# A change to a kernel

A Trainium2 kernel in Tile for eight cores. Each change is traced through the code before it is run; then its result is given, and at the end why.

## The inputs

From the reference program:

~~~python
D_MODEL = 1024
BATCH = 1
SEQ = 1024
DEPTH = 1
MIX_WIDTH = D_MODEL
POOL_WIDTH = MIX_WIDTH // 2
POOL_WINDOWS = (2, 4, 8, 16)
N_POOL_GROUPS = len(POOL_WINDOWS)
POOL_GROUP_DIM = POOL_WIDTH // N_POOL_GROUPS
ATTN_WIDTH = MIX_WIDTH - POOL_WIDTH
HEAD_DIM = 64
N_Q_HEADS = ATTN_WIDTH // HEAD_DIM
N_KV_HEADS = 2
GQA_GROUP = N_Q_HEADS // N_KV_HEADS
WINDOW = 128
BLOCK = 128
N_BUCKETS = 32
MAX_EXACT = N_BUCKETS // 2
MAX_DISTANCE = 128
IN_WIDTH = POOL_WIDTH + N_Q_HEADS * HEAD_DIM + 2 * N_KV_HEADS * HEAD_DIM
D_FF = -(-(8 * D_MODEL) // (3 * 256)) * 256
EPS = 1e-6
NEG_INF = -1e30
kernel_name = "hybrid_pool_swa_sink_t5bias_block"
_drawn_inputs = setup_float32
def setup_float32(seed: int = 0) -> dict:
    key = jax.random.key(0)
    ks = jax.random.split(key, 16)
    f32 = jnp.float32
    def w(k, shape, fan_in):
        return jax.random.normal(k, shape, f32) * (fan_in ** -0.5)
    def gain(k, shape):
        return 1.0 + 0.05 * jax.random.normal(k, shape, f32)
    return {
        "x": jax.random.normal(ks[0], (BATCH, SEQ, D_MODEL), f32),
        "g_pre_mix": gain(ks[1], (DEPTH, D_MODEL)),
        "w_in": w(ks[2], (DEPTH, D_MODEL, IN_WIDTH), D_MODEL),
        "w_pool": w(ks[3], (DEPTH, N_POOL_GROUPS, POOL_GROUP_DIM, POOL_GROUP_DIM), POOL_GROUP_DIM),
        "pool_scale": 1.0 + 0.1 * jax.random.normal(ks[4], (DEPTH, POOL_WIDTH), f32),
        "rel_bias": 0.5 * jax.random.normal(ks[5], (N_BUCKETS, N_Q_HEADS), f32),
        "sinks": 0.5 * jax.random.normal(ks[6], (DEPTH, N_Q_HEADS), f32),
        "w_out": w(ks[7], (DEPTH, MIX_WIDTH, D_MODEL), MIX_WIDTH),
        "g_post_mix": gain(ks[8], (DEPTH, D_MODEL)),
        "g_pre_ffn": gain(ks[9], (DEPTH, D_MODEL)),
        "w_gate": w(ks[10], (DEPTH, D_MODEL, D_FF), D_MODEL),
        "w_up": w(ks[11], (DEPTH, D_MODEL, D_FF), D_MODEL),
        "w_down": w(ks[12], (DEPTH, D_FF, D_MODEL), D_FF),
        "g_post_ffn": gain(ks[13], (DEPTH, D_MODEL)),
    }
def setup_float32(seed=0):
    import zlib
    import numpy as np
    out = dict(_drawn_inputs(seed))
    spreads = {}
    factors = {'sinks': 8.0}
    for name, (base, spread) in spreads.items():
        noise = np.random.default_rng([zlib.crc32(name.encode()), seed]).standard_normal(out[name].shape)
        drawn = base * np.exp(spread * noise) if base else spread * noise
        out[name] = __import__('jax').numpy.asarray(drawn.astype(out[name].dtype))
    for name, factor in factors.items():
        out[name] = (out[name] * factor).astype(out[name].dtype)
    return out
def setup_inputs():
    return {k: jnp.asarray(v).astype(jnp.bfloat16) for k, v in setup_float32(0).items()}
~~~

## The kernel

This version passes the check below. Lines that stand in the diff are not repeated here, as marked.

~~~python
import math
import ml_dtypes
import numpy as np
import concourse.bass as bass
import concourse.tile as tile
from concourse import mybir
from concourse.libnrt import (
    PhysicalAddress,
    get_dma_mask_from_physical,
    logical_to_physical_core_id,
)
BF = mybir.dt.bfloat16
F32 = mybir.dt.float32
ALU = mybir.AluOpType
ACTF = mybir.ActivationFunctionType
ET = mybir.EngineType
NEG = -1e30
EPS = 1e-6
NF = 11
def input_shard_spec():
    return {
        "w_gate": (None, None, "hbm"),
        "w_up": (None, None, "hbm"),
# ... lines 24 to 75 stand in the diff
        base = arm.logical - rank
        for tgt, o, i in plan(rank):
            phys = logical_to_physical_core_id(base + tgt, arm.node_id_4)
            pa = PhysicalAddress.from_phys(phys)
            mask = get_dma_mask_from_physical(arm.pa.phys, phys)
            cc.remote_dma(o, i, remote_sem=sem, pid=pa.pnc, routing_id=pa.rid,
                          dma_engine_mask=mask)
        if acquire is not None:
            total = 0
            if rank == 0:
                for r in range(8):
                    ps = logical_to_physical_core_id(base + r, arm.node_id_4)
# ... lines 88 to 94 stand in the diff
        return pp.tile([128, 512], F32, name=nm, tag="ps")
    def after(ins_, on):
        tc.add_manual_dep(
            ins_.ins, on.ins.name,
            mybir.DependencyInfo(mybir.DependencyClass.Sync, mybir.DependencyReason.DATA),
            reason="paced load")
    rxm = sb.tile([128, 2, 1024], BF, name="rxm")
    rxf = sb.tile([128, 2, 1024], BF, name="rxf")
    gat = sb.tile([128, 2, 4, 1024], BF, name="gat")
    ids = sb.tile([128, 2, 128], BF, name="ids")
    xt = sb.tile([128, 3, 1024], BF, name="xt")
    wkd = sb.tile([128, 8, 2, 64], BF, name="wkd")
    wv = sb.tile([128, 8, 64], BF, name="wv")
    wq = sb.tile([128, 8, 256], BF, name="wq")
# ... lines 109 to 116 stand in the diff
    pscb = sb.tile([128, 2], BF, name="pscb")
    wpl = sb.tile([128, 2, 128], BF, name="wpl")
    gpm = sb.tile([128, 1024], BF, name="gpm")
    gpf = sb.tile([128, 1024], BF, name="gpf")
    wg = sb.tile([128, 8, 1408], BF, name="wg")
    wup = sb.tile([128, 8, 1408], BF, name="wup")
    wdn = sb.tile([128, NF, 1024], BF, name="wdn")
    wgv = ins["w_gate"][0].rearrange("(c p) n -> p c n", p=128)
    wuv = ins["w_up"][0].rearrange("(c p) n -> p c n", p=128)
# ... lines 126 to 132 stand in the diff
    s_tp, s_sp = s_pid % 2, s_pid // 2
    row0 = nc.sync.snap(s_sp * 256)
# ... lines 135 to 141 stand in the diff
        nc.gpsimd.dma_start(out=wkd[:, :, j, :], in_=win[:, :, bass.ds(p_tp * 64 + 1024, 64)])
# ... lines 143 to 154 stand in the diff
        load(wout[:, 2 * j:2 * j + 2, :],
# ... lines 156 to 166 stand in the diff
            b = min(a + 2, NF)
# ... lines 168 to 202 stand in the diff
    def rstd_of(ms, nm):
        v = wk.tile([128, 1], F32, name=f"v_{nm}", tag="v_rstd", bufs=4)
        r = wk.tile([128, 1], F32, name=f"r_{nm}", tag="r_rstd", bufs=4)
        if len(ms) == 2:
            nc.vector.scalar_tensor_tensor(v[:], ms[0], EPS, ms[1], ALU.add, ALU.add)
        else:
# ... lines 209 to 219 stand in the diff
        return diag
    def tp_pe(src, diag, nm):
        res = []
        for hb in range(2):
            ps = bank(f"tp_{nm}{hb}")
            for c in range(4):
                k = hb * 4 + c
                nc.tensor.matmul(ps[:, c * 128:(c + 1) * 128],
                                 lhsT=src[:, k * 128:(k + 1) * 128], rhs=diag[:],
                                 start=True, stop=True)
            res.append(ps)
        return res
    def tp_ev(res, gsel, dst):
        nc.vector.tensor_tensor(
            dst[:, 0:4, :], res[0][:].rearrange("p (c n) -> p c n", c=4),
            gk[:, gsel, 0:4].unsqueeze(2).to_broadcast([128, 4, 128]), ALU.mult)
        for c in range(4):
            nc.scalar.activation(dst[:, 4 + c, :], res[1][:, c * 128:(c + 1) * 128],
                                 ACTF.Copy, scale=gkf[:, gsel, 4 + c:5 + c])
    hT = sb.tile([128, 8, 384], BF, name="hT")
# ... lines 240 to 246 stand in the diff
    def proj_q(b):
        r0 = 128 + b * 128
        qps = bank(f"qps{b}")
        for hp in range(2):
            for k in range(8):
                nc.tensor.matmul(qps[:, hp * 128:(hp + 1) * 128],
                                 lhsT=wq[:, k, hp * 128:(hp + 1) * 128],
                                 rhs=hT[:, k, r0:r0 + 128], start=(k == 0), stop=(k == 7))
        nc.vector.tensor_scalar_mul(qT[:, :, b * 128:(b + 1) * 128],
                                    qps[:, 0:256].rearrange("p (a n) -> p a n", a=2), 0.125)
    def proj_k(b):
        c0, c1 = (0, 256) if b == 0 else (256, 384)
        kps = bank(f"kps{b}")
        for k in range(8):
            nc.tensor.matmul(kps[:, 0:c1 - c0],
                             lhsT=wkd[:, k, :, :].rearrange("p a n -> p (a n)"),
                             rhs=hT[:, k, c0:c1], start=(k == 0), stop=(k == 7))
        nc.scalar.copy(kT[:, c0:c1], kps[:, 0:c1 - c0])
    def proj_v(b):
        blks = (0, 1) if b == 0 else (2,)
        vps = bank(f"vps{b}")
        for i, t in enumerate(blks):
            for k in range(8):
                nc.tensor.matmul(vps[:, i * 128:(i + 1) * 128].rearrange("p (a n) -> p a n", a=2),
# ... lines 271 to 289 stand in the diff
            for hp in range(2):
                nc.tensor.matmul(res[par][:, hp * 256:(hp + 1) * 256],
                                 lhsT=qT[par * 64:(par + 1) * 64, hp, b * 128:(b + 1) * 128],
# ... lines 293 to 331 stand in the diff
    def attn_pv(b, PT):
        o = bank(f"o{b}")
        for kb in range(2):
            nc.tensor.matmul(o[:], lhsT=vd[:, b + kb, :],
                             rhs=PT[:, kb, :, :].rearrange("p h n -> p (h n)"),
                             start=(kb == 0), stop=(kb == 1))
        ov = o[:].rearrange("p (a h n) -> p a h n", a=2, h=2)
# ... lines 339 to 368 stand in the diff
            nc.tensor.matmul(mp[:, s * 128:(s + 1) * 128], lhsT=wpl[:, s, :], rhs=dT[:, s, :],
                             start=True, stop=True)
        for s in range(2):
            nc.scalar.activation(mixT[:, s, b * 128:(b + 1) * 128], mp[:, s * 128:(s + 1) * 128],
                                 ACTF.Copy, scale=psc[:, s:s + 1])
    msend = sb.tile([128, 2, 1024], BF, name="msend")
    fsend = sb.tile([128, 2, 1024], BF, name="fsend")
    x2b = sb.tile([128, 2, 1024], BF, name="x2b")
    h2T = sb.tile([128, 2, 8, 128], BF, name="h2T")
    aT = sb.tile([128, 2, NF, 128], BF, name="aT")
# ... lines 379 to 397 stand in the diff
                s = slice(hf * 512, (hf + 1) * 512)
# ... lines 399 to 404 stand in the diff
                nc.tensor.matmul(sm[hf][:], lhsT=ident, rhs=rx[:, b, s], start=False, stop=True)
# ... lines 406 to 422 stand in the diff
            nf = min(2, NF - f0)
            ps = pp.tile([128, 2, 2, 128], F32, name=f"gu{b}{f0}", tag="ps")
            for gu, w in ((0, wg), (1, wup)):
                for j in range(nf):
                    for k in range(8):
                        nc.tensor.matmul(ps[:, gu, j, :],
                                         lhsT=w[:, k, (f0 + j) * 128:(f0 + j + 1) * 128],
                                         rhs=h2T[:, b, k, :], start=(k == 0), stop=(k == 7))
            sg = wk.tile([128, 2, 128], F32, name=f"sg{b}{f0}", tag="sg", bufs=3)
            nc.scalar.activation(sg[:, 0:nf, :], ps[:, 0, 0:nf, :], ACTF.Silu)
            nc.vector.tensor_tensor(aT[:, b, f0:f0 + nf, :], sg[:, 0:nf, :], ps[:, 1, 0:nf, :], ALU.mult)
    def ffn_down(b):
        fp = [bank(f"fp{b}{i}") for i in range(2)]
        for hf in range(2):
            s = slice(hf * 512, (hf + 1) * 512)
            for f in range(NF):
                nc.tensor.matmul(fp[hf][:], lhsT=aT[:, b, f, :], rhs=wdn[:, f, s],
                                 start=(f == 0), stop=(f == NF - 1))
            if hf == 0:
                nc.scalar.copy(fsend[:, b, s], fp[hf][:])
            else:
                nc.vector.tensor_copy(fsend[:, b, s], fp[hf][:])
            sem = cc.sems[2 + 2 * b + hf]
            _send(tc, cc, lambda r: [(r ^ 1, rxf[:, b, s], fsend[:, b, s])], sem)
            cc.wait_inc(sem, 16, acquire=[rxf[:, b, s]])
# ... lines 448 to 513 stand in the diff
        ffn_up(1, 6, NF)
        f1 = ffn_down(1)
        fin(1, f1)
~~~

## The check

Each version is built for the chip and then run in the instruction-level simulator with its race detector on. The run must end, and the outputs must be finite and agree with the reference within bounds. A version can fail by a data race, a semaphore race, a deadlock, NaN or inf, wrong values, a read of memory that it has not written, or a refusal by the build. The simulator fills memory that was never written with NaN and refuses most reads of bytes that still belong to an earlier tile. Tile gives a tile its slot at its first write; tiles of one tag take their slots in the order in which the code first writes them, while other ready work may be reordered; a deadlock over slots is found when the kernel is built.

## Change 1, to the kernel above

~~~diff
--- before.py
+++ after.py
@@ -24,52 +24,53 @@
         "w_down": (None, "hbm", None),
     }
 def _bucket_onehot():
-    onehot = np.zeros((32, 384), np.float32)
-    mask = np.full((8, 384), NEG, np.float32)
-    for j in range(128, 256):
-        n = 255 - j
+    onehot = np.zeros((32, 128), np.float32)
+    for n in range(128):
         if n < 16:
             b = n
         else:
             b = min(16 + int(math.log(n / 16.0) / math.log(8.0) * 16.0), 31)
-        onehot[b, j] = 1.0
-        mask[:, j] = 0.0
-    return onehot.astype(ml_dtypes.bfloat16), mask
+        onehot[b, 127 - n] = 1.0
+    return onehot.astype(ml_dtypes.bfloat16)
 def _core_table():
     t = np.zeros((8, 128, 40), np.float32)
     for r in range(8):
+        t[r, :, 3] = NEG if r // 2 == 0 else 3e38
+    return t
+def _band_table():
+    t = np.zeros((8, 128, 2, 2, 2, 128), np.float32)
+    n = np.arange(128)
+    for r in range(8):
         sp, tp = r // 2, r % 2
-        w = [(2, 4), (8, 16)][tp]
-        t[r, :, 0] = float(tp)
-        t[r, :, 1] = 1.0 / w[0]
-        t[r, :, 2] = 1.0 / w[1]
-        t[r, :, 3] = 0.0 if sp == 0 else 1.0
-        for s in range(2):
-            for i in range(16):
-                c = w[s] / min(i + 1, w[s]) if sp == 0 else 1.0
-                t[r, :, 4 + s * 16 + i] = c
-    return t
+        for blk in range(2):
+            first = sp == 0 and blk == 0
+            for s in range(2):
+                w = [(2, 4), (8, 16)][tp][s]
+                cnt = np.minimum(n + 1, w) if first else np.full(128, w)
+                lag = n[None, :] - n[:, None]
+                cur = ((lag >= 0) & (lag < w)) / cnt[None, :] - (lag == 0)
+                prev = np.zeros((128, 128)) if first else ((lag + 128) < w) / cnt[None, :]
+                t[r, :, blk, s, 0, :] = prev
+                t[r, :, blk, s, 1, :] = cur
+    return t.astype(ml_dtypes.bfloat16)
 def kernel(tc, ins, outs):
     nc = tc.nc
     out = outs[0]
-    x = ins["x"]
-    w_in = ins["w_in"]
-    onehot_np, mask_np = _bucket_onehot()
-    c_onehot = nc.inline_tensor(onehot_np, name="c_onehot")
-    c_mask = nc.inline_tensor(mask_np, name="c_mask")
+    c_onehot = nc.inline_tensor(_bucket_onehot(), name="c_onehot")
     c_core = nc.inline_tensor(_core_table(), name="c_core")
+    c_band = nc.inline_tensor(_band_table(), name="c_band")
     c_id = nc.inline_tensor(
         np.stack([np.eye(128), np.eye(128)[::-1]], 1).astype(ml_dtypes.bfloat16),
         name="c_id",
     )
-    d_rb = nc.dram_tensor("d_rb", [8, 768], BF)
+    d_rb = nc.dram_tensor("d_rb", [8, 384], BF)
     with (
         tc.sbuf_pool(name="sb", bufs=1) as sb,
         tc.sbuf_pool(name="wk", bufs=2) as wk,
         tc.psum_pool(name="pp", bufs=8) as pp,
         tc.manual_schedule(),
     ):
-        _kernel(tc, nc, ins, out, sb, wk, pp, c_onehot, c_mask, c_core, c_id, d_rb)
+        _kernel(tc, nc, ins, out, sb, wk, pp, c_onehot, c_core, c_band, c_id, d_rb)
 def _send(tc, cc, plan, sem, acquire=None):
     for arm in tc.SwitchCoreId([ET.Pool], n=512):
         rank = arm.logical % 8
@@ -88,7 +89,7 @@
                     total += bin(get_dma_mask_from_physical(ps, arm.pa.phys)).count("1")
             if total:
                 cc.wait_inc(sem, total, acquire=[acquire])
-def _kernel(tc, nc, ins, out, sb, wk, pp, c_onehot, c_mask, c_core, c_id, d_rb):
+def _kernel(tc, nc, ins, out, sb, wk, pp, c_onehot, c_core, c_band, c_id, d_rb):
     x2d = ins["x"][0]
     win = ins["w_in"][0].rearrange("(c p) n -> p c n", p=128)
     def bank(nm):
@@ -109,8 +110,7 @@
     wu = sb.tile([128, 8, 256], BF, name="wu")
     wout = sb.tile([128, 4, 1024], BF, name="wout")
     relb = sb.tile([32, 8], BF, name="relb")
-    oneh = sb.tile([32, 384], BF, name="oneh")
-    mskr = sb.tile([8, 384], F32, name="mskr")
+    oneh = sb.tile([32, 128], BF, name="oneh")
     gk = sb.tile([128, 2, 8], BF, name="gk")
     ct = sb.tile([128, 40], F32, name="ct")
     snk = sb.tile([128, 4], BF, name="snk")
@@ -126,7 +126,6 @@
     wdv = ins["w_down"][0].rearrange("(c p) n -> p c n", p=128)
     nc.scalar.dma_start(out=relb[:], in_=ins["rel_bias"][:, :])
     nc.scalar.dma_start(out=oneh[:], in_=c_onehot[:])
-    nc.scalar.dma_start(out=mskr[:], in_=c_mask[:])
     nc.scalar.dma_start(out=ids[:], in_=c_id[:])
     nc.scalar.dma_start(out=gk[:, 0, :], in_=ins["g_pre_mix"][0].rearrange("(c p) -> p c", p=128))
     s_pid = nc.sync.partition_id()
@@ -135,7 +134,6 @@
     rowh = nc.sync.snap((s_sp * 256 + 896) % 1024)
     nc.sync.dma_start(out=xt[:, 1, :], in_=x2d[bass.ds(row0, 128), :])
     nc.sync.dma_start(out=xt[:, 0, :], in_=x2d[bass.ds(rowh, 128), :])
-    nc.sync.dma_start(out=wq[:], in_=win[:, :, bass.ds(s_tp * 256 + 512, 256)])
     p_pid = nc.gpsimd.partition_id()
     p_tp = p_pid % 2
     for j in range(2):
@@ -143,12 +141,30 @@
     nc.gpsimd.dma_start(out=wv[:], in_=win[:, :, bass.ds(p_tp * 64 + 1152, 64)])
     nc.gpsimd.dma_start(out=snk[:], in_=ins["sinks"][:, bass.ds(p_tp * 4, 4)].to_broadcast([128, 4]))
     nc.gpsimd.dma_start(out=ct[:], in_=c_core[bass.ds(p_pid, 1), :, :].rearrange("o p n -> (o p) n"))
-    last = [nc.sync.dma_start(out=xt[:, 2, :], in_=x2d[bass.ds(row0 + 128, 128), :])]
+    mhalf = sb.tile([128, 1], F32, name="mhalf")
+    nc.vector.memset(mhalf[:], -0.5)
+    ident, anti = ids[:, 0, :], ids[:, 1, :]
+    warm = sb.tile([128, 1], F32, name="warm")
+    nc.scalar.activation(warm[:], mhalf[:], ACTF.Exp)
+    rps = bank("rps")
+    nc.tensor.matmul(rps[0:8, 0:128], lhsT=relb[:], rhs=oneh[:], start=True, stop=True)
+    rb = sb.tile([8, 384], BF, name="rb")
+    nc.vector.memset(rb[:, 0:128], NEG)
+    nc.vector.memset(rb[:, 256:384], NEG)
+    nc.vector.tensor_copy(rb[:, 128:256], rps[0:8, 0:128])
+    nc.sync.dma_start(out=d_rb[:], in_=rb[:])
+    last = [nc.sync.dma_start(out=wq[:], in_=win[:, :, bass.ds(s_tp * 256 + 512, 256)]),
+            nc.sync.dma_start(out=xt[:, 2, :], in_=x2d[bass.ds(row0 + 128, 128), :])]
+    bias0 = sb.tile([128, 4, 128], BF, name="bias0")
+    bias1 = sb.tile([128, 4, 256], BF, name="bias1")
+    hoff = nc.sync.snap(s_tp * (4 * 384))
+    nc.sync.dma_start(out=bias1[:], in_=bass.AP(d_rb[:].tensor, hoff, [[1, 128], [384, 4], [1, 256]]))
     def load(o, i):
         d = nc.sync.dma_start(out=o, in_=i)
         if len(last) >= 3:
             after(d, last[-3])
         last.append(d)
+        return d
     load(wu[:], win[:, :, bass.ds(s_tp * 256, 256)])
     wo = ins["w_out"][0]
     for j in range(2):
@@ -156,11 +172,12 @@
              wo[bass.ds(s_tp * 256 + 512 * j, 256), :].rearrange("(c p) n -> p c n", p=128))
     load(gpm[:], ins["g_post_mix"][:, :].to_broadcast([128, 1024]))
     ffn_cols = [(a, a + 256 if a < 1280 else 1408) for a in range(0, 1408, 256)]
-    load(wg[:, :, 0:256], wgv[:, :, 0:256])
-    load(wup[:, :, 0:256], wuv[:, :, 0:256])
+    for a, b in ffn_cols[:2]:
+        load(wg[:, :, a:b], wgv[:, :, a:b])
+        load(wup[:, :, a:b], wuv[:, :, a:b])
     def ffn_loads(dep):
         n0 = len(last)
-        for a, b in ffn_cols[1:]:
+        for a, b in ffn_cols[2:]:
             load(wg[:, :, a:b], wgv[:, :, a:b])
             load(wup[:, :, a:b], wuv[:, :, a:b])
         for a in range(0, NF, 2):
@@ -168,35 +185,16 @@
             load(wdn[:, a:b, :], wdv[:, a:b, :])
         load(gpf[:], ins["g_post_ffn"][:, :].to_broadcast([128, 1024]))
         after(last[n0], dep)
-    mhalf = sb.tile([128, 1], F32, name="mhalf")
-    nc.vector.memset(mhalf[:], -0.5)
-    nc.vector.memset(gat[:], 0.0)
-    ident, anti = ids[:, 0, :], ids[:, 1, :]
-    warm = sb.tile([128, 1], F32, name="warm")
-    nc.scalar.activation(warm[:], mhalf[:], ACTF.Exp)
-    rps = bank("rps")
-    nc.tensor.matmul(rps[0:8, 0:384], lhsT=relb[:], rhs=oneh[:], start=True, stop=True)
-    rb = sb.tile([8, 768], BF, name="rb")
-    nc.vector.memset(rb[:, 384:768], NEG)
-    nc.vector.tensor_tensor(rb[:, 0:384], rps[0:8, 0:384], mskr[:], ALU.add)
-    nc.gpsimd.dma_start(out=d_rb[:], in_=rb[:])
     gkf = sb.tile([128, 2, 8], F32, name="gkf")
-    nc.vector.tensor_copy(gkf[:, 0, :], gk[:, 0, :])
-    bias = [sb.tile([128, 4, 256], BF, name=f"bias{b}") for b in range(2)]
-    hoff = nc.gpsimd.snap(p_tp * (4 * 768))
-    moff = nc.gpsimd.snap(p_tp * (4 * 768) + (p_pid < 2) * 384)
-    dt_ = d_rb[:].tensor
-    def skew(off, n):
-        return bass.AP(dt_, off, [[1, 128], [768, 4], [1, n]])
-    def bias_loads():
-        nc.gpsimd.dma_start(out=bias[0][:, :, 0:128], in_=skew(moff, 128))
-        nc.gpsimd.dma_start(out=bias[0][:, :, 128:256], in_=skew(hoff + 128, 128))
+    band = sb.tile([128, 2, 2, 2, 128], BF, name="band")
+    def late_loads():
+        nc.gpsimd.dma_start(
+            out=band[:], in_=c_band[bass.ds(p_pid, 1)].rearrange("o p b s k n -> (o p) b s k n"))
         nc.gpsimd.dma_start(
             out=pscb[:],
             in_=ins["pool_scale"][0].rearrange("(g p) -> p g", p=128)[:, bass.ds(p_tp * 2, 2)])
         nc.gpsimd.dma_start(
             out=wpl[:], in_=ins["w_pool"][0].rearrange("g c d -> c g d")[:, bass.ds(p_tp * 2, 2), :])
-        nc.gpsimd.dma_start(out=bias[1][:], in_=skew(hoff, 256))
         nc.gpsimd.dma_start(out=gk[:, 1, :], in_=ins["g_pre_ffn"][0].rearrange("(c p) -> p c", p=128))
     nsnk = sb.tile([128, 4], F32, name="nsnk")
     psc = sb.tile([128, 2], F32, name="psc")
@@ -209,11 +207,18 @@
             nc.vector.tensor_scalar_add(v[:], ms[0], EPS)
         nc.gpsimd.tensor_tensor(r[:], v[:], mhalf[:], ALU.pow)
         return r
-    def sumsq(ap, n, nm):
-        junk = wk.tile([128, n], BF, name=f"j_{nm}", tag=f"junk{n}")
-        ms = wk.tile([128, 1], F32, name=f"ms_{nm}", tag="ms", bufs=6)
-        nc.scalar.activation(junk[:], ap, ACTF.Square, scale=1.0 / 32.0, accum_out=ms[:])
+    def sumsq(ap, n, nm, eng="act"):
+        junk = wk.tile([128, n], BF, name=f"j_{nm}", tag=f"junk_{eng}{n}")
+        ms = wk.tile([128, 1], F32, name=f"ms_{nm}", tag="ms", bufs=8)
+        if eng == "act":
+            nc.scalar.activation(junk[:], ap, ACTF.Square, scale=1.0 / 32.0, accum_out=ms[:])
+        else:
+            nc.vector.scalar_tensor_tensor(junk[:], ap, 1.0 / 1024.0, ap, ALU.mult, ALU.mult,
+                                           accum_out=ms[:])
         return ms
+    def xnorm(t):
+        ms = [sumsq(xt[:, t, 0:512], 512, f"xa{t}"), sumsq(xt[:, t, 512:1024], 512, f"xb{t}", "dve")]
+        return rstd_of([ms[0][:], ms[1][:]], f"x{t}")
     def mkdiag(r, nm):
         diag = wk.tile([128, 128], BF, name=f"dg_{nm}", tag="diag")
         nc.vector.tensor_scalar_mul(diag[:], ident, r[:])
@@ -240,7 +245,7 @@
     kT = sb.tile([128, 384], BF, name="kT")
     vd = sb.tile([128, 3, 128], BF, name="vd")
     qT = sb.tile([128, 2, 256], BF, name="qT")
-    uT = sb.tile([128, 2, 272], F32, name="uT")
+    uN = sb.tile([128, 3, 256], BF, name="uN")
     mixT = sb.tile([128, 4, 256], BF, name="mixT")
     def hslice(t):
         return hT[:, :, t * 128:(t + 1) * 128]
@@ -271,19 +276,31 @@
                                  lhsT=hT[:, k, t * 128:(t + 1) * 128],
                                  rhs=wv[:, k, :].unsqueeze(1).to_broadcast([128, 2, 64]),
                                  start=(k == 0), stop=(k == 7))
-        t0, n = blks[0], len(blks)
+        return vps
+    def v_ev(b, vps):
+        t0, n = (0, 2) if b == 0 else (2, 1)
         nc.vector.tensor_copy(vd[:, t0:t0 + n, :],
                               vps[:, 0:n * 128].rearrange("p (a n) -> p a n", a=n))
-    def proj_u(b):
-        c0, n, d0 = (112, 144, 0) if b == 0 else (256, 128, 144)
-        ups = bank(f"ups{b}")
+    def proj_u(blks):
+        ups = bank(f"ups{blks[0]}")
+        for i, t in enumerate(blks):
+            for k in range(8):
+                nc.tensor.matmul(ups[:, i * 256:(i + 1) * 256], lhsT=hT[:, k, t * 128:(t + 1) * 128],
+                                 rhs=wu[:, k, :], start=(k == 0), stop=(k == 7))
+        return ups
+    def u_ev(blks, ups):
+        for i, t in enumerate(blks):
+            nc.vector.tensor_copy(uN[:, t, :], ups[:, i * 256:(i + 1) * 256])
+    def band_mm(b):
+        bp = bank(f"bp{b}")
         for s in range(2):
-            for k in range(8):
-                nc.tensor.matmul(ups[:, s * n:(s + 1) * n], lhsT=wu[:, k, s * 128:(s + 1) * 128],
-                                 rhs=hT[:, k, c0:c0 + n], start=(k == 0), stop=(k == 7))
-        nc.vector.tensor_copy(uT[:, :, d0:d0 + n], ups[:, 0:2 * n].rearrange("p (a n) -> p a n", a=2))
-        if b == 0:
-            nc.vector.tensor_scalar_mul(uT[:, :, 0:16], uT[:, :, 0:16], ct[:, 3:4])
+            for kind in range(2):
+                nc.tensor.matmul(bp[:, s * 128:(s + 1) * 128],
+                                 lhsT=uN[:, b + kind, s * 128:(s + 1) * 128],
+                                 rhs=band[:, b, s, kind, :], start=(kind == 0), stop=(kind == 1))
+        dT = wk.tile([128, 2, 128], BF, name=f"dT{b}", tag="dT")
+        nc.vector.tensor_copy(dT[:], bp[:, 0:256].rearrange("p (s n) -> p s n", s=2))
+        return dT
     def scores(b):
         res = [bank(f"sps{b}{par}") for par in range(2)]
         for par in range(2):
@@ -293,39 +310,53 @@
                                  rhs=kT[par * 64:(par + 1) * 64, b * 128:b * 128 + 256],
                                  start=(hp == 0), stop=False)
         for par in range(2):
-            nc.tensor.matmul(res[par][:].rearrange("p (a n) -> p a n", a=2), lhsT=anti,
-                             rhs=bias[b][:, par::2, :], start=False, stop=True)
+            v = res[par][:].rearrange("p (a n) -> p a n", a=2)
+            if b == 0:
+                nc.tensor.matmul(v[:, :, 0:128], lhsT=anti, rhs=bias0[:, par::2, :],
+                                 start=False, stop=False)
+                nc.tensor.matmul(v[:, :, 128:256], lhsT=anti, rhs=bias1[:, par::2, 128:256],
+                                 start=False, stop=True)
+            else:
+                nc.tensor.matmul(v, lhsT=anti, rhs=bias1[:, par::2, :], start=False, stop=True)
         return res
-    def softmax(b, S):
-        P = wk.tile([128, 4, 256], BF, name=f"P{b}", tag="P")
-        m = wk.tile([128, 2, 2], F32, name=f"m{b}", tag="m")
-        nm = wk.tile([128, 2, 2], F32, name=f"nm{b}", tag="nm")
-        es = wk.tile([128, 2, 4], F32, name=f"es{b}", tag="es")
-        rs = wk.tile([128, 4], F32, name=f"rs{b}", tag="rs")
-        nsv = nsnk[:].rearrange("p (h a) -> p a h", a=2)
-        for par in range(2):
-            sl = S[par][:].rearrange("p (a n) -> p a n", a=2)
-            nc.vector.reduce_max(m[:, par, :], sl, axis=mybir.AxisListType.X)
-            nc.vector.scalar_tensor_tensor(nm[:, par, :], m[:, par, :], -1.0, nsv[:, par, :],
-                                           ALU.mult, ALU.min)
-            for hp in range(2):
-                nc.scalar.activation(P[:, 2 * par + hp, :], S[par][:, hp * 256:(hp + 1) * 256],
-                                     ACTF.Exp, bias=nm[:, par, hp:hp + 1],
-                                     accum_out=rs[:, 2 * par + hp:2 * par + hp + 1])
-        nc.vector.tensor_sub(es[:, 0, :].rearrange("p (a h) -> p a h", a=2), nm[:], nsv)
-        nc.scalar.activation(es[:, 1, :], es[:, 0, :], ACTF.Exp)
-        return P, es, rs
-    def softmax_fin(P, es, rs):
+    nsv = nsnk[:].rearrange("p (h a) -> p a h", a=2)
+    class SM:
+        pass
+    def sm_new(b, S):
+        o = SM()
+        o.b, o.S = b, S
+        o.P = wk.tile([128, 4, 256], BF, name=f"P{b}", tag="P")
+        o.m = wk.tile([128, 2, 2], F32, name=f"m{b}", tag="m")
+        o.nm = wk.tile([128, 2, 2], F32, name=f"nm{b}", tag="nm")
+        o.es = wk.tile([128, 2, 4], F32, name=f"es{b}", tag="es")
+        o.rs = wk.tile([128, 4], F32, name=f"rs{b}", tag="rs")
+        return o
+    def sm_max(o, par):
+        sl = o.S[par][:].rearrange("p (a n) -> p a n", a=2)
+        nc.vector.reduce_max(o.m[:, par, :], sl, axis=mybir.AxisListType.X)
+        nc.vector.scalar_tensor_tensor(o.nm[:, par, :], o.m[:, par, :], -1.0, nsv[:, par, :],
+                                       ALU.mult, ALU.min)
+        if par == 1:
+            nc.vector.tensor_sub(o.es[:, 0, :].rearrange("p (a h) -> p a h", a=2), o.nm[:], nsv)
+    def sm_exp(o, par):
+        for hp in range(2):
+            nc.scalar.activation(o.P[:, 2 * par + hp, :], o.S[par][:, hp * 256:(hp + 1) * 256],
+                                 ACTF.Exp, bias=o.nm[:, par, hp:hp + 1],
+                                 accum_out=o.rs[:, 2 * par + hp:2 * par + hp + 1])
+        if par == 1:
+            nc.scalar.activation(o.es[:, 1, :], o.es[:, 0, :], ACTF.Exp)
+    def sm_fin(o):
+        P, es, rs = o.P, o.es, o.rs
         nc.vector.tensor_add(rs[:], rs[:], es[:, 1, :])
         nc.vector.reciprocal(rs[:], rs[:])
         for i in range(4):
             nc.vector.tensor_scalar_mul(P[:, i, :], P[:, i, :], rs[:, i:i + 1])
     def attn_pt(b, P):
-        PT = wk.tile([128, 2, 4, 128], BF, name=f"PT{b}", tag="PT")
         pt = pp.tile([128, 4, 2, 128], BF, name=f"ptp{b}", tag="ps")
         for i in range(4):
             for kb in range(2):
                 nc.tensor.transpose(pt[:, i, kb, :], P[:, i, kb * 128:(kb + 1) * 128], ident)
+        PT = wk.tile([128, 2, 4, 128], BF, name=f"PT{b}", tag="PT")
         nc.vector.tensor_copy(PT[:, :, 0:2, :].rearrange("p k h n -> p h k n"), pt[:, 0:2, :, :])
         nc.scalar.copy(PT[:, :, 2:4, :].rearrange("p k h n -> p h k n"), pt[:, 2:4, :, :])
         return PT
@@ -339,30 +370,6 @@
         bs = slice(b * 128, (b + 1) * 128)
         nc.scalar.copy(mixT[0:64, 2:4, bs], ov[0:64, 0, :, :])
         nc.vector.tensor_copy(mixT[64:128, 2:4, bs], ov[64:128, 1, :, :])
-    def pool_pre(b):
-        U = uT[:, :, b * 128:b * 128 + 144]
-        al = ct[:, 0:1]
-        s2 = wk.tile([128, 2, 144], F32, name=f"s2{b}", tag="s2")
-        s4 = wk.tile([128, 2, 144], F32, name=f"s4{b}", tag="s4")
-        s8 = wk.tile([128, 2, 144], F32, name=f"s8{b}", tag="s8")
-        dT = wk.tile([128, 2, 128], BF, name=f"dT{b}", tag="dT")
-        nc.vector.tensor_add(s2[:, :, 1:144], U[:, :, 1:144], U[:, :, 0:143])
-        nc.vector.tensor_add(s4[:, 1, 3:144], s2[:, 1, 3:144], s2[:, 1, 1:142])
-        nc.vector.scalar_tensor_tensor(s4[:, 0, 12:144], s2[:, 0, 10:142], al, s2[:, 0, 12:144],
-                                       ALU.mult, ALU.add)
-        nc.vector.scalar_tensor_tensor(s8[:, 0, 16:144], s4[:, 0, 12:140], al, s4[:, 0, 16:144],
-                                       ALU.mult, ALU.add)
-        nc.vector.scalar_tensor_tensor(s8[:, 1, 8:144], s4[:, 1, 4:140], al, s4[:, 1, 8:144],
-                                       ALU.mult, ALU.add)
-        nc.vector.scalar_tensor_tensor(s2[:, 1, 16:144], s8[:, 1, 8:136], al, s8[:, 1, 16:144],
-                                       ALU.mult, ALU.add)
-        fin = [s8[:, 0, :], s2[:, 1, :]]
-        for s in range(2):
-            if b == 0:
-                nc.vector.tensor_mul(fin[s][:, 16:32], fin[s][:, 16:32], ct[:, 4 + 16 * s:20 + 16 * s])
-            nc.vector.scalar_tensor_tensor(dT[:, s, :], fin[s][:, 16:144], ct[:, 1 + s:2 + s],
-                                           U[:, s, 16:144], ALU.mult, ALU.subtract)
-        return dT
     def pool_mm(b, dT):
         mp = bank(f"mp{b}")
         for s in range(2):
@@ -379,19 +386,22 @@
     outb = sb.tile([128, 2, 1024], BF, name="outb")
     def outproj(b):
         mx = [bank(f"mx{b}{i}") for i in range(2)]
-        for kc in range(4):
+        for i, kc in enumerate((0, 1, 2, 3)):
             for hf in range(2):
                 nc.tensor.matmul(mx[hf][:], lhsT=mixT[:, kc, b * 128:(b + 1) * 128],
                                  rhs=wout[:, kc, hf * 512:(hf + 1) * 512],
-                                 start=(kc == 0), stop=(kc == 3))
+                                 start=(i == 0), stop=(i == 3))
         nc.scalar.copy(msend[:, b, 0:512], mx[0][:])
         e = nc.vector.tensor_copy(msend[:, b, 512:1024], mx[1][:])
         _send(tc, cc, lambda r: [(r ^ 1, rxm[:, b, :], msend[:, b, :])], cc.sems[b])
         cc.wait_inc(cc.sems[b], 16, acquire=[rxm[:, b, :]])
         return mx, e
-    def post(b, ps, own, rx, g, res, dst, nm, on_pe=True):
-        fg = wk.tile([128, 1024], F32, name=f"fg_{nm}", tag="fg_post", bufs=2)
-        ms = []
+    class Post:
+        pass
+    def post_sum(b, ps, own, rx, g, nm, on_pe=True):
+        o = Post()
+        o.nm, o.b = nm, b
+        o.fg = wk.tile([128, 1024], F32, name=f"fg_{nm}", tag="fg_post", bufs=2)
         if on_pe:
             sm = [bank(f"sum_{nm}{i}") for i in range(2)]
             for hf in range(2):
@@ -399,6 +409,7 @@
                 nc.tensor.matmul(sm[hf][:], lhsT=ident, rhs=own[:, b, s], start=True, stop=False)
         else:
             sm = [wk.tile([128, 512], F32, name=f"sum_{nm}{i}", tag="sum_post") for i in range(2)]
+        ms = []
         for hf in range(2):
             s = slice(hf * 512, (hf + 1) * 512)
             if on_pe:
@@ -406,17 +417,23 @@
             else:
                 nc.vector.tensor_tensor(sm[hf][:], ps[hf][:], rx[:, b, s], ALU.add)
             ms.append(sumsq(sm[hf][:], 512, f"{nm}{hf}"))
-            nc.vector.tensor_tensor(fg[:, s], sm[hf][:], g[:, s], ALU.mult)
-        r = rstd_of([ms[0][:], ms[1][:]], nm)
+            nc.vector.tensor_tensor(o.fg[:, s], sm[hf][:], g[:, s], ALU.mult)
+        o.r = rstd_of([ms[0][:], ms[1][:]], nm)
+        return o
+    def post_res(o, res, dst):
         for hf in range(2):
             s = slice(hf * 512, (hf + 1) * 512)
-            nc.vector.scalar_tensor_tensor(dst[:, b, s], fg[:, s], r[:], res[:, s], ALU.mult, ALU.add)
-    def mid_a(b, mx):
-        post(b, mx, msend, rxm, gpm, xt[:, 1 + b, :], x2b, f"m{b}")
-        ms = [sumsq(x2b[:, b, i * 512:(i + 1) * 512], 512, f"y{b}{i}") for i in range(2)]
+            nc.vector.scalar_tensor_tensor(dst[:, o.b, s], o.fg[:, s], o.r[:], res[:, s],
+                                           ALU.mult, ALU.add)
+    def mid_sum(b, mx):
+        return post_sum(b, mx, msend, rxm, gpm, f"m{b}")
+    def mid_res(b, o):
+        post_res(o, xt[:, 1 + b, :], x2b)
+        ms = [sumsq(x2b[:, b, 0:512], 512, f"y{b}0"),
+              sumsq(x2b[:, b, 512:1024], 512, f"y{b}1", "dve")]
         r = rstd_of([ms[0][:], ms[1][:]], f"y{b}")
         return mkdiag(r, f"y{b}")
-    def mid_b(b, dg):
+    def mid_tp(b, dg):
         tp_ev(tp_pe(x2b[:, b, :], dg, f"y{b}"), 1, h2T[:, b, :, :])
     def ffn_up(b, lo, hi):
         for f0 in range(lo, hi, 2):
@@ -448,66 +465,84 @@
         return fp
     outv = out[0].rearrange("(s b p) d -> p b s d", b=2, p=128)
     def fin(b, fp):
-        post(b, fp, fsend, rxf, gpf, x2b[:, b, :], outb, f"o{b}", on_pe=(b == 1))
+        o = post_sum(b, fp, fsend, rxf, gpf, f"o{b}", on_pe=(b == 1))
+        post_res(o, x2b[:, b, :], outb)
         def plan(r):
             sp, tp = r // 2, r % 2
             s = slice(tp * 512, (tp + 1) * 512)
             return [(0, gat[:, b, sp, s], outb[:, b, s])]
         _send(tc, cc, plan, cc.sems[6 + b], acquire=gat[:, b, :, :])
         nc.sync.dma_start(out=outv[:, b], in_=gat[:, b, :, :])
+    r1 = xnorm(1)
+    d1 = mkdiag(r1, "x1")
+    t1 = tp_pe(xt[:, 1, :], d1, "x1")
+    r0 = xnorm(0)
+    tp_ev(t1, 0, hslice(1))
+    d0 = mkdiag(r0, "x0")
+    t0 = tp_pe(xt[:, 0, :], d0, "x0")
+    tp_ev(t0, 0, hslice(0))
+    r2 = xnorm(2)
+    nc.vector.tensor_scalar_mul(nsnk[:], snk[:], -1.0)
+    nc.vector.tensor_scalar_min(bias0[:], bias1[:, :, 0:128], ct[:, 3:4])
+    late_loads()
+    nc.gpsimd.memset(gat[:].bitcast(F32), 0.0)
     with tc.collective(
         replica_groups=[list(range(8))],
         shared_outs=[rxm[:], rxf[:], gat[:]],
         sems=8,
     ) as cc:
-        r1 = rstd_of([sumsq(xt[:, 1, :], 1024, "x1")[:]], "x1")
-        d1 = mkdiag(r1, "x1")
-        r0 = rstd_of([sumsq(xt[:, 0, :], 1024, "x0")[:]], "x0")
-        d0 = mkdiag(r0, "x0")
-        bias_loads()
-        t1 = tp_pe(xt[:, 1, :], d1, "x1")
-        tp_ev(t1, 0, hslice(1))
-        t0 = tp_pe(xt[:, 0, :], d0, "x0")
-        tp_ev(t0, 0, hslice(0))
-        nc.vector.tensor_scalar_mul(nsnk[:], snk[:], -1.0)
         proj_q(0)
         proj_k(0)
-        r2 = rstd_of([sumsq(xt[:, 2, :], 1024, "x2")[:]], "x2")
         S0 = scores(0)
+        s0 = sm_new(0, S0)
+        sm_max(s0, 0)
+        sm_exp(s0, 0)
+        sm_max(s0, 1)
+        sm_exp(s0, 1)
+        v0 = proj_v(0)
+        v_ev(0, v0)
+        u0 = proj_u((0, 1))
+        sm_fin(s0)
         d2 = mkdiag(r2, "x2")
-        sm0 = softmax(0, S0)
-        proj_v(0)
-        proj_u(0)
+        u_ev((0, 1), u0)
         t2 = tp_pe(xt[:, 2, :], d2, "x2")
-        softmax_fin(*sm0)
-        dT0 = pool_pre(0)
+        PT0 = attn_pt(0, s0.P)
+        dT0 = band_mm(0)
         nc.vector.tensor_copy(psc[:], pscb[:])
+        attn_pv(0, PT0)
+        pool_mm(0, dT0)
         nc.vector.tensor_copy(gkf[:, 1, :], gk[:, 1, :])
-        pool_mm(0, dT0)
-        PT0 = attn_pt(0, sm0[0])
         tp_ev(t2, 0, hslice(2))
-        attn_pv(0, PT0)
+        m0, e0 = outproj(0)
+        ffn_loads(e0)
         proj_q(1)
         proj_k(1)
-        m0, e0 = outproj(0)
-        ffn_loads(e0)
         S1 = scores(1)
-        sm1 = softmax(1, S1)
+        s1 = sm_new(1, S1)
+        sm_max(s1, 0)
+        p0 = mid_sum(0, m0)
+        sm_exp(s1, 0)
+        sm_max(s1, 1)
+        v1 = proj_v(1)
+        u1 = proj_u((2,))
+        dy0 = mid_res(0, p0)
+        sm_exp(s1, 1)
         nc.scalar.activation(warm[:], mhalf[:], ACTF.Silu)
-        proj_v(1)
-        proj_u(1)
-        softmax_fin(*sm1)
-        dT1 = pool_pre(1)
-        dy0 = mid_a(0, m0)
+        v_ev(1, v1)
+        u_ev((2,), u1)
+        sm_fin(s1)
+        mid_tp(0, dy0)
+        PT1 = attn_pt(1, s1.P)
+        dT1 = band_mm(1)
+        attn_pv(1, PT1)
         pool_mm(1, dT1)
-        PT1 = attn_pt(1, sm1[0])
-        attn_pv(1, PT1)
-        mid_b(0, dy0)
+        ffn_up(0, 0, 2)
         m1, e1 = outproj(1)
-        ffn_up(0, 0, 6)
-        dy1 = mid_a(1, m1)
-        ffn_up(0, 6, NF)
-        mid_b(1, dy1)
+        ffn_up(0, 2, 8)
+        p1 = mid_sum(1, m1)
+        dy1 = mid_res(1, p1)
+        ffn_up(0, 8, NF)
+        mid_tp(1, dy1)
         f0 = ffn_down(0)
         ffn_up(1, 0, 6)
         fin(0, f0)
~~~

### Trace

1. The hunks in order.
   - Tables: `_bucket_onehot` shrinks to [32,128] and the mask goes. `_core_table` keeps only column 3. `_band_table` is new, [8,128,2,2,2,128] bf16. `d_rb` becomes [8,384].
   - `_kernel` head: `oneh` is [32,128], `mskr` goes, and the `wq` load moves behind the `d_rb` write.
   - Bias build: `rps`, `rb` and the `d_rb` store move up, the store now on sync. `bias1` is loaded by a skewed access pattern, and `bias0` is declared.
   - Loads: two column blocks of `wg`/`wup` go first, and `ffn_loads` starts from `ffn_cols[2:]`.
   - Setup block: the memset of `gat`, the old bias code and `nc.vector.tensor_copy(gkf[:, 0, :], gk[:, 0, :])` are removed. `band` and `late_loads` are added.
   - `sumsq` gains a DVE form with tags `junk_act512` and `junk_dve512`, and `ms` has 8 buffers. `xnorm` is new.
   - Pooling: `uT` becomes `uN` [128,3,256], and `band_mm` replaces `pool_pre`. `proj_v` and `proj_u` return their bank.
   - `scores` has two bias matmuls for b == 0. Softmax is split into `sm_*`, and `post` is split in two.
   - Main order: normalisation of tiles 1 and 0 happens before the collective, and the rest is reordered.

2. Bias table. Is the diagonal still right? The old row put distance n at j = 255 - n. The new one-hot puts it at 127 - n and copies into `rb[:, 128:256]`, so again 255 - n. For n = 0 that is 255, for n = 127 it is 128. Columns 0:128 and 256:384 are NEG from two memsets. All 384 columns of `rb` are written before the store.

3. Skewed read. The largest index for tp = 1 is 1536 + 127 + 3*384 + 255 = 3070, and `d_rb` holds 3072 elements. Within a head row the index reaches 382, under 384. Partitions come from dim 0 of the SBUF side. The store and the load are both on the sync queue, which alone orders nothing: the Trainium skill's DMA page says the completion semaphore must be waited for. The access pattern names the `d_rb` tensor, so Tile's history can see the read after write. The printed lines show no escape from that.

4. `bias0`. `nc.vector.tensor_scalar_min(bias0[:], bias1[:, :, 0:128], ct[:, 3:4])` takes NEG for ranks 0 and 1 and 3e38 otherwise. 3e38 is finite in fp32, so the minimum leaves `bias1` unchanged on the other ranks. This equals the old masked half for `p_pid < 2`. `ct` is loaded by gpsimd earlier. `scores(0)` adds columns 0:128 and 128:256 of each head pair, each once, onto the open group. The bank is covered.

5. Who writes each changed small tile before its first read? `warm` and `mhalf` are written early. `nsnk` is written before the collective and read in `sm_max`. `psc` is copied from `pscb` before `pool_mm(0, dT0)`.
   - `gk[:, 0, :]` is loaded on the scalar queue.
   - `gkf` is declared by `gkf = sb.tile([128, 2, 8], F32, name="gkf")`.
   - The only printed write left in the new version is `nc.vector.tensor_copy(gkf[:, 1, :], gk[:, 1, :])`, after `pool_mm(0, dT0)`.

6. Does anything read `gkf[:, 0, :]`? The unchanged `tp_ev` has `nc.scalar.activation(dst[:, 4 + c, :], res[1][:, c * 128:(c + 1) * 128], ACTF.Copy, scale=gkf[:, gsel, 4 + c:5 + c])`. The new main body calls `tp_ev(t1, 0, hslice(1))`, so gsel = 0.
   - c = 0 reads `gkf[:, 0, 4:5]`, and c = 3 reads `gkf[:, 0, 7:8]`.
   - The vector half uses `gk[:, gsel, 0:4]`, which is loaded; only the scalar half depends on `gkf`.
   - `tp_ev(t0, 0, hslice(0))` and later `tp_ev(t2, 0, hslice(2))` read the same columns.

7. Could a hidden line write it? The marked gaps of the listing all stand in the hunks. The region around the declaration is printed in full: `gkf` is followed by `band`, `late_loads`, `nsnk` and `psc`. The section around `hT`, `kT` and `uN` has no copy either. The late copy of index 1 touches other columns and comes after the first two `tp_ev` calls. So the bytes of `gkf[:, 0, 4:8]` have no writer on any schedule, and at the first read the tile has not been written at all. The simulator holds NaN there; the access itself is a read of memory never written.

8. `band_mm`. lhsT is `uN[:, b + kind, ...]`: for b = 0 tiles 0 and 1, for b = 1 tiles 1 and 2. `u_ev((0, 1), u0)` and `u_ev((2,), u1)` write them first. With kind 0, row i of the previous block has lag n - i + 128; for i = 127, n = 0 it is 1, right. The subtracted `lag == 0` gives mean minus u. The two s groups use disjoint columns and run one after the other, so the second start clears nothing still being accumulated.

9. PSUM slots, tag `ps`, 8 banks. `t1` and `t0` take four, free after `tp_ev`. Then q, k, two for S0, v0, u0, two for t2, pt and bp follow. S0 is last read by `sm_exp(s0, 1)` before `v0`, so at most about five are live. In the second half mx, S1, the sums, v1 and u1 stay within eight: m0's banks end at the `msend` copies because `on_pe` is true, S1 plus sums plus v1 and u1 make six. No slot cycle shows.

10. `sumsq` on DVE. The factor 1/1024 equals (1/32) squared, with an fp32 `ms`. `ms` has 8 slots and each pair is consumed by `rstd_of` at once. The skill does not say how an accumulator output of `scalar_tensor_tensor` combines; a sum is the natural reading, left as a small doubt.

11. `gat` memset. bf16 [128,2,4,1024] viewed as fp32 has 512 in the last dim, on SBUF, legal for gpsimd. It precedes `tc.collective`, which names `gat` in `shared_outs`.

12. Weighing. The missing copy into `gkf[:, 0, :]` is certain on every core and met in the first transposed evacuation, before the collective. Any NaN in `hT` or the outputs would be its consequence. The accumulator doubt is only a possibility and could show only at the end. The forecast is that the check stops at a read of never-written memory, at the scale operand of the first `tp_ev`.

Verdict before the run: it reads memory that it has not written, or goes out of bounds (chance of passing: 3 in 100).

### Result

The version read memory that it had not written, or went out of bounds.

~~~text
concourse.bass_interp.WorkerFailure: Worker process crashed during simulation: 1 (exit code 1), 2 (exit code 1), 3 (exit code 1), 4 (exit code 1), 5 (exit code 1), 6 (exit code 1), 7 (exit code 1), 8 (exit code 1)
Worker 1 raised RuntimeError: Attempt to read data for sbuf tensor gkf_166 (id: 33) accessed memory that's uninitialized
(The other workers' errors are in this exception's `raised`, and on stderr.)
~~~

## Trying a fix

Steps 5 to 7 found this: `gkf_166` in the message is `gkf`, whose columns `gkf[:, 0, 4:8]` are read as `scale` in `tp_ev` with no writer. The repair must supply the removed copy from `gk[:, 0, :]`, before `tp_ev(t1, 0, hslice(1))`.

~~~diff
--- before.py
+++ after.py
@@ -187,4 +187,5 @@
         after(last[n0], dep)
     gkf = sb.tile([128, 2, 8], F32, name="gkf")
+    nc.vector.tensor_copy(gkf[:, 0, :], gk[:, 0, :])
     band = sb.tile([128, 2, 2, 2, 128], BF, name="band")
     def late_loads():
~~~

The copy writes all eight columns of index 0 from the loaded `gk[:, 0, :]`, and program order puts it before all three `tp_ev` calls with `gsel` 0. It adds no tile and no PSUM bank. The remaining risk is a second fault behind the first: the skewed read of `d_rb`, the DVE accumulator, or a race in the reordered collective section. The build already finished, so a slot deadlock is unlikely. Chance of passing: 88 in 100.

The patched version passed the check.

The run confirms the cause in the simulator; the patched version was not run on a chip. The patch cures the fault: the gains of index 0 are supplied again, and of the change only the deletion of that copy is taken back. The pass does not prove each other hunk alone.

## Why change 1 failed

The rule that decides is the check's own: a read of memory that was never written, as the `scale` operand of an activation, is refused. Before the change, the copy of index 0 stood right after the declaration of `gkf` and ahead of the collective, in program order before each `tp_ev` call, and Tile's tracking made the activations wait for it.

The result of a chip would be harmed too (not run): by the code, the channels of `dst[:, 4 + c, :]`, half of `hT`, would be scaled by whatever bytes lay in `gkf`, since nothing else supplies the gain.

The trace in hindsight. The forecast of the kind of failure was right; that the first `tp_ev` is the reader remains likely, since the message names no instruction. Steps 5 and 6 decided it, and step 7 ruled out a writer in left-out lines. In step 3 the clause that the sync queue alone "orders nothing" is too wide: within one ring a later packet's write comes after an earlier packet's read. A read after an earlier write, which is the case of `d_rb`, is indeed not ordered there.

The patched version keeps every line of the failing version and adds one. Its pass settles, for the simulator and these inputs, that the outputs computed with the accumulator output of step 10 agree with the reference within bounds, and that the store and load of `d_rb` in step 3 raise no race. That the banks of step 9 do not deadlock was already shown by the failing version, which was built and reached the simulator. The rough count "about five" is not confirmed, since a pass does not say how many banks were live.

To carry over. When a rewrite deletes a setup block and moves its statements elsewhere, look, per tile and per index, for what still reads the bytes of each deleted write, also in unchanged helpers such as `tp_ev` with `gsel` 0. Where something does, find another write that comes before that read. A surviving write to row 1 of a tile says nothing about row 0.
